# A change to a kernel

A Trainium2 kernel in raw Bass. Each change is traced through the code before it is run; then its result is given, and at the end why.

## The inputs

From the reference program:

~~~python
D_MODEL = 2048
BATCH = 1
SEQ = 256
DEPTH = 2
N_MIXERS = 2
N_ATTN_LAYERS = (DEPTH + 1) // 2
N_SSM_LAYERS = DEPTH // 2
N_HEADS = 16
HEAD_DIM = D_MODEL // N_HEADS
DILATED_GROUPS = ((128, 1), (512, 4), (2048, 16))
N_DGROUPS = len(DILATED_GROUPS)
ATTN_BLOCK = 128
QK_COLS = N_DGROUPS * N_HEADS * HEAD_DIM
V_COLS = N_HEADS * HEAD_DIM
ATTN_IN_COLS = 2 * QK_COLS + V_COLS
SSM_GROUP = 16
SSM_NGROUPS = D_MODEL // SSM_GROUP
SSM_STATE = 64
STEP_MIN = 0.001
STEP_MAX = 0.1
D_FF = 5632
CONV_W = 3
EPS = 1e-6
kernel_name = "hybrid_dilated_attn_s5_convffn_adaln"
~~~

The reference program's inputs, by name, type and shape:

~~~text
x: float32 [1, 256, 2048]
c: float32 [1, 2048]
ada_w: float32 [2, 2048, 12288]
ada_b: float32 [2, 12288]
norm1_g: float32 [2, 2048]
norm2_g: float32 [2, 2048]
attn_w_in: float32 [1, 2048, 14336]
attn_w_out: float32 [1, 2048, 2048]
ssm_w_in: float32 [1, 2048, 2048]
ssm_log_step: float32 [1, 128]
ssm_a_re: float32 [1, 128, 64]
ssm_a_im: float32 [1, 128, 64]
ssm_b_re: float32 [1, 128, 64, 16]
ssm_b_im: float32 [1, 128, 64, 16]
ssm_c_re: float32 [1, 128, 16, 64]
ssm_c_im: float32 [1, 128, 16, 64]
ssm_d: float32 [1, 2048]
ssm_w_gate: float32 [1, 2048, 2048]
ssm_w_out: float32 [1, 2048, 2048]
ffn_w_up: float32 [2, 2048, 11264]
ffn_conv_w: float32 [2, 3, 11264]
ffn_conv_b: float32 [2, 11264]
ffn_w_down: float32 [2, 5632, 2048]
final_norm_g: float32 [2048]
~~~

## The kernel

This version passes the check below. Parts that the changes do not touch are left out, as marked.

~~~python
import functools
import math
from contextlib import ExitStack
import numpy as np
import concourse.bass as bass
from concourse import mybir
F32 = mybir.dt.float32
F32R = mybir.dt.float32r
I32 = mybir.dt.int32
ALU = mybir.AluOpType
ACT = mybir.ActivationFunctionType
AX = mybir.AxisListType
P = 128
D = 2048
T = 256
# ... lines 16 to 21 left out
FB = F // P
HALF = FB // 2
EPS = 1e-6
SG, SC, SP_ = 128, 16, 64
TILES = SG * SP_ // P
# ... lines 27 to 42 left out
class Stream:
    def __init__(self, name, base, blocks_before, slots, uses, count, pieces, ring, tight, ada, sum_due, take_due,
# ... lines 45 to 48 left out
        self.wide = name in WIDE
# ... lines 50 to 148 left out
def build(nc, a, out):
    st = plan()
    ctx = ExitStack()
    with ctx:
# ... lines 153 to 158 left out
        with nc.sbuf_tensor("before", [P, 2 * HALF * T + 2 * KT * T], F32) as before:
            pass
        a_hl, h_hl = sb("a_hl", [HALF, 2, T], F32R), sb("h_hl", [KT, 2, T], F32R)
        a_hi, a_lo, h_hi, h_lo = a_hl[:, :, 0], a_hl[:, :, 1], h_hl[:, :, 0], h_hl[:, :, 1]
# ... lines 163 to 205 left out
        a_flat = before[:, 0:2 * HALF * T]
        h_flat = before[:, 2 * HALF * T:2 * HALF * T + 2 * KT * T]
        ef, _ = cut(a_flat, 8 * T, 4, TILES, 2, 8)
        squares, _ = cut(a_flat, 8 * T, KT, T)
        diag, _ = cut(a_flat, 4 * T, MODB, 32)
        acc_late, _ = cut(a_flat, 4 * T, MODW)
        c_raw, o = cut(a_flat, 24 * T, TILES, 2, SC)
        lam, o = cut(a_flat, o, KT, CHUNK, 4, 2)
        lam_t, o = cut(a_flat, o, 4, 2, SP_)
        t4a, o = cut(a_flat, o, TILES, 4)
        t4b, o = cut(a_flat, o, TILES, 4)
        prep, o = cut(a_flat, o, 14, TILES)
# ... lines 218 to 221 left out
        early += [cut(a_flat, 0, MODW)[0]] + [ada[:, n, :] for n in range(ADA)]
# ... lines 223 to 278 left out
        ps1 = bank("ps1", [1024])
        ps0 = bank("ps0", [512])
# ... lines 281 to 284 left out
        first_ps = [v.rearrange("p (c f) -> p c f", c=MODB) for v in (proj[0][:, 0:MODB * 32], ps1[:, 0:MODB * 32])]
        early_ps = [pout[:, 8:8 + MODB], pout[:, 8 + MODB:8 + 2 * MODB]]
        mean_ps, rstd_ps = pout[:, 0:2], pout[:, T:2 * T]
        e_ps = [ps1[:, q * 512:(q + 1) * 512].rearrange("p (r q a) -> p r q a", r=2, q=4) for q in range(2)]
        k_ps = [pmisc[:, 0:CHUNK * SC], pout[:, 0:CHUNK * SC]]
        y_ps = [ps0, pturn]
# ... lines 291 to 352 left out
        def tails_before(name):
            n = 0
            for s in st.values():
                if s.name == name:
                    return n
                if s.wide and not s.name.startswith(("up", "qkv")):
# ... lines 359 to 381 left out
        def _(sp):
# ... lines 383 to 433 left out
            def ffn(layer):
                w = a["w_up"][layer]
                d = a["w_down"][layer]
                for half, h in enumerate("ab"):
                    u0 = 22 * half
# ... lines 439 to 443 left out
                    weights(f"down{layer}{h}", lambda i, b: d[half, i * st[f"down{layer}{h}"].blocks + b])
# ... lines 445 to 458 left out
        def _(act):
# ... lines 460 to 519 left out
            def spread_lam(g):
                def f(i):
                    act.wait_ge(lam_out, 32)
                    act.dma_start(lamr_d[:, g], lam_d[g].unsqueeze(1).broadcast_to([KT, SC, CHUNK * 512])).then_inc(lamr_out, 16)
# ... lines 524 to 534 left out
            def evacuate(s, i0, hl, m):
                def f(i):
# ... lines 537 to 544 left out
                    if s.wide:
# ... lines 546 to 577 left out
            def out_high(i0, hl):
                def f(i):
                    head = 2 * (i + i0) + hl
                    act.wait_ge(pv_done, head + 1)
                    nc.scalar.activation(a_hi[:, head, :], pout[:, 0:T], ACT.Copy).then_inc(o_hi, 1)
# ... lines 583 to 670 left out
            def up(name, layer, carry):
# ... lines 672 to 681 left out
                def tap2(pl, side):
                    def f(i):
                        pair = pair0 + i * (s.blocks // 2) + pl
                        fb = f0 + i * (s.blocks // 2) + pl
                        if s.wide:
# ... lines 687 to 690 left out
                        nc.scalar.activation(conv[:, pl % 2, side, :], whole[:, side, :] if s.wide else proj[side][:, 0:T],
# ... lines 692 to 694 left out
                        if side == 1:
                            if s.wide:
# ... lines 697 to 701 left out
                def act_high(pl):
                    def f(i):
                        pair = pair0 + i * (s.blocks // 2) + pl
                        dst = pair0 % HALF + i * (s.blocks // 2) + pl
                        act.wait_ge(gated_ready, pair + 1)
                        nc.scalar.activation(a_hi[:, dst, :], gated[:, pl % 2, :], ACT.Copy).then_inc(act_hi, 1)
                    return f
                late = {}
                for pl in range(s.blocks // 2):
                    for side in range(2) if s.wide else ():
                        late.setdefault(4 * pl + 4 + 2 * side, []).append(tail(pl, side))
                    late.setdefault(4 * pl + 4 + s.wide, []).append(tap2(pl, 0))
                    late.setdefault(4 * pl + 6 + s.wide, []).append(tap2(pl, 1))
# ... lines 715 to 789 left out
            def gelu(n):
                def f(i):
# ... lines 792 to 795 left out
                    nc.scalar.activation(a_hi[:, n, :], geluo[:, n % 2, :], ACT.Copy).then_inc(g_hi, 1)
# ... lines 797 to 835 left out
        def _(dve):
# ... lines 837 to 912 left out
            def take_first(q):
# ... lines 914 to 916 left out
                V.tensor_tensor(diag, first_ps[q], lane[:].unsqueeze(1).broadcast_to([P, MODB, 32]), ALU.mult
# ... lines 918 to 922 left out
            def first_scale(half):
                ks = slice(half * KT // 2, (half + 1) * KT // 2)
                dve.wait_ge(mod_ready, 2 * half + 2)
                V.scalar_tensor_tensor(out=hscale[:, ks], in0=mod[:, 0, KT:2 * KT][:, ks], scalar=1.0,
                                       in1=gains[:, 0, ks], op0=ALU.add, op1=ALU.mult).then_inc(scale_made, 1)
                dve.wait_ge(scale_made, half + 1)
# ... lines 929 to 1103 left out
            def softmax(i0, hl):
                def f(i):
# ... lines 1106 to 1110 left out
                    V.scalar_tensor_tensor(out=s0, in0=rel[:, :, P:T], scalar=slope,
                                           in1=ps0[:, 0:NG * P].rearrange("p (g k) -> p g k", g=NG),
                                           op0=ALU.mult, op1=ALU.add).then_inc(s_biased, 1)
                    V.scalar_tensor_tensor(out=s1, in0=rel, scalar=slope,
                                           in1=ps1[:, 0:NG * T].rearrange("p (g k) -> p g k", g=NG),
# ... lines 1116 to 1129 left out
            def out_low(i0, hl):
                def f(i):
                    head = 2 * (i + i0) + hl
                    dve.wait_ge(o_hi, head + 1)
                    V.tensor_tensor(a_lo[:, head, :], pout[:, 0:T], a_hi[:, head, :].bitcast(F32),
# ... lines 1135 to 1153 left out
            def heads(name, i0, carry, keep):
                s = st[name]
                late = {}
                for hl in range(2):
                    for m in range(7) if s.wide else ():
# ... lines 1159 to 1168 left out
            def table(n):
                def f(i):
# ... lines 1171 to 1174 left out
                    for k, t in ((0, tab_a), (1, tab_b)):
                        V.tensor_tensor(t, e[:, 2 + k].unsqueeze(3).broadcast_to([P, 8, 8, 8]),
                                        e[:, k].unsqueeze(2).broadcast_to([P, 8, 8, 8]), ALU.mult).then_inc(tab_link, 1)
# ... lines 1178 to 1182 left out
            def c_powers(n):
                def f(i):
                    done = 8 * n
                    dve.wait_ge(cp_in_s[n % 3], 16 * (n // 3 + 1))
                    for nk, to, k in ((1, 1, 0), (2, 2, 1), (1, 4, 2)):
                        m = nk * 2 * SC
                        c = cp_o[:, n % 3, :, 0:nk, :].rearrange("p q k m -> p q (k m)")
                        for t, r in ((cp_a, 0), (cp_b, 1)):
                            V.tensor_tensor(t[:, :, 0:m], c, power[:, 4 * n:4 * n + 4, k, r:r + 1].broadcast_to([P, 4, m]),
# ... lines 1192 to 1194 left out
                        for x in range(nk):
                            half = lambda t, r: t[:, :, (2 * x + r) * SC:(2 * x + r + 1) * SC]
                            V.tensor_tensor(cp_o[:, n % 3, :, to + x, 0:SC], half(cp_a, 0), half(cp_b, 1), ALU.add)
                            ins = V.tensor_tensor(cp_o[:, n % 3, :, to + x, SC:2 * SC], half(cp_a, 1), half(cp_b, 0),
# ... lines 1199 to 1205 left out
            def b_powers(n):
                def f(i):
# ... lines 1208 to 1210 left out
                    for t, r in ((bp_a, 0), (bp_b, 1)):
                        V.tensor_tensor(t, b, v[:, :, r, :].unsqueeze(2).broadcast_to([P, 4, 2, SP_]),
# ... lines 1213 to 1218 left out
            def residual(name, layer, gate, carry=None, keep=False):
# ... lines 1220 to 1222 left out
                def add(b):
                    def f(i):
# ... lines 1225 to 1229 left out
                        if s.wide:
# ... lines 1231 to 1252 left out
            def up(name, layer, carry):
# ... lines 1254 to 1264 left out
                def taps10(pl, side):
                    def f(i):
# ... lines 1267 to 1272 left out
                        src, made = (whole[:, side], conv2) if s.wide else (proj[side], block_out)
# ... lines 1274 to 1278 left out
                        if side == 1:
                            if s.wide:
# ... lines 1281 to 1287 left out
                for pl in range(s.blocks // 2):
                    for side in range(2):
                        if s.wide:
                            late.setdefault(4 * pl + 4 + 2 * side, []).append(join_halves(pl, side))
                        late.setdefault(4 * pl + 4 + 2 * side + s.wide, []).append(taps10(pl, side))
# ... lines 1293 to 1313 left out
            over_ri = lambda v: v.unsqueeze(1).broadcast_to([P, 2, 4, NCH])
            def spread_k(n):
                def f(i):
                    dve.wait_ge(kb_done, n + 1)
                    wait(dve, y_done, n - 1)
                    V.tensor_tensor(kd[:, n % 2],
                                    k_ps[n % 2].rearrange("p (k o) -> p k o", k=CHUNK).unsqueeze(2).broadcast_to([P, CHUNK, 8, SC]),
                                    own[:].unsqueeze(1).unsqueeze(3).broadcast_to([P, CHUNK, 8, SC]),
                                    ALU.mult).then_inc(kd_made, 1)
                return f
            def turn_in(n):
                def f(i):
# ... lines 1326 to 1336 left out
                    for r in range(2):
                        flat = lambda v: v.rearrange("p q a -> p (q a)")
                        V.tensor_tensor_scan(flat(z[:, r]), flat(magt[:, n % 2]), flat(zin[:, r]), 0.0,
# ... lines 1340 to 1387 left out
        def _(pool):
# ... lines 1389 to 1409 left out
            wide = lambda v, w: v.unsqueeze(2).broadcast_to([P, TILES, w])
# ... lines 1411 to 1418 left out
            link(G.tensor_tensor(t16a, cr, wide(ncim, SC), ALU.mult))
            link(G.tensor_tensor(t16b, ci, wide(cim, SC), ALU.mult))
            link(G.tensor_tensor(cr, cr, wide(cre, SC), ALU.mult))
            link(G.tensor_tensor(cr, cr, t16b, ALU.subtract))
            link(G.tensor_tensor(ci, ci, wide(ncre, SC), ALU.mult))
# ... lines 1424 to 1427 left out
            for re, im in ((e_re, e_im), (ef[:, 2, :, 0, :], ef[:, 3, :, 0, :])):
# ... lines 1429 to 1432 left out
                for lg in range(3):
# ... lines 1434 to 1436 left out
                    link(G.tensor_tensor(ta, ar, wide(pr, w), ALU.mult))
                    link(G.tensor_tensor(tb, ai, wide(pi, w), ALU.mult))
                    link(G.tensor_tensor(re[:, :, w:2 * w], ta, tb, ALU.subtract))
                    link(G.tensor_tensor(ta, ar, wide(pi, w), ALU.mult))
                    link(G.tensor_tensor(tb, ai, wide(pr, w), ALU.mult))
                    link(G.tensor_tensor(im[:, :, w:2 * w], ta, tb, ALU.add))
                    double(pr, pi)
            nothing = zero[:].unsqueeze(2).broadcast_to([P, TILES, 8])
# ... lines 1445 to 1448 left out
            def mix(i0, hl):
                def f(i):
                    head = 2 * (i + i0) + hl
                    pool.wait_ge(rden_ready, head + 1)
                    for n, v in ((0, s0), (1, s1)):
# ... lines 1454 to 1457 left out
                        G.tensor_tensor(v[:, 0, :], v[:, 0, :], small[:, 6 + n:7 + n].broadcast_to([P, P + n * P]),
# ... lines 1459 to 1484 left out
            def up(name, carry):
# ... lines 1486 to 1488 left out
                def low_act(pl):
                    def f(i):
                        pair = pair0 + i * (s.blocks // 2) + pl
                        dst = pair0 % HALF + i * (s.blocks // 2) + pl
                        pool.wait_ge(act_hi, pair + 1)
                        G.tensor_tensor(a_lo[:, dst, :], gated[:, pl % 2, :], a_hi[:, dst, :].bitcast(F32),
# ... lines 1495 to 1509 left out
            def magnitudes(n):
                def f(i):
                    wait(pool, scanned, 2 * (n - 1))
                    G.tensor_tensor(magt[:, n % 2], mag[:, 4 * n:4 * n + 4].unsqueeze(2).broadcast_to([P, 4, NCH]),
                                    not_first[:].unsqueeze(1).broadcast_to([P, 4, NCH]), ALU.mult).then_inc(mag_made, 1)
                return f
            def g_low(n):
                def f(i):
                    pool.wait_ge(g_hi, n + 1)
                    G.tensor_tensor(a_lo[:, n, :], geluo[:, n % 2, :], a_hi[:, n, :].bitcast(F32),
# ... lines 1520 to 1530 left out
            late = {}
            def whole(b):
                def f(i):
                    n = i * s.blocks + b
                    wait(pool, gm_ready, n - 1)
                    G.tensor_tensor(gfull[:, b % 2, :], a_hi[:, n, :].bitcast(F32), a_lo[:, n, :].bitcast(F32),
                                    ALU.add).then_inc(gf_ready, 1)
                return f
            def gate_low(b):
                def f(i):
                    n = i * s.blocks + b
                    pool.wait_ge(gg_hi, n + 1)
                    G.tensor_tensor(h_lo[:, n, :], gmul[:, b % 2, :], h_hi[:, n, :].bitcast(F32),
                                    ALU.subtract).then_inc(gg_lo, 1)
                return f
            for b in range(s.blocks):
                late.setdefault(s.end_of[b] + 3, []).append(whole(b))
                late.setdefault(s.end_of[b] + 6, []).append(gate_low(b))
            carry = run_steps(pool, s.count, s.length, lambda i, j: None, late, carry=sooner(carry, 2), keep=True)
            residual("ssm_out", 3, carry)
            ffn(1, 4)
        @block.tensor
        def _(pe):
            mm = nc.tensor.matmul
            def products(s, hi, lo, ready, cross=False):
                def piece(i, j, signals, cut_at=None, rest=False):
                    b, k0, nk, last = s.pieces[j]
                    n = s.number(i, j)
                    held = s.name in HELD
                    first = isinstance(i, int) and i == 0 and b == 0
                    if k0 == 0 or held:
                        wait(pe, block_out, s.block(i, b) - (1, 2, 2, 3, 2, 1)[min(b, 5) if s.crossed else 0])
                    pe.wait_ge(lo_ready, n + 1)
                    o = home(s, b)
                    carries, rides = b < s.crossed and b % 2 == 0, b < s.crossed and b % 2 == 1
                    both = proj[b % 2][:, :]
                    hl = a_hl if hi is a_hi else h_hl
                    for k in range(cut_at if rest else k0, cut_at if cut_at and not rest else k0 + nk):
                        if first:
                            ready(k + 1)
                        w = slice((k - k0) * P, (k - k0 + 1) * P)
                        end = last and k == k0 + nk - 1
                        if s.wide:
                            if end:
                                mm(o, w_lo[:, j % LAG, w], hi[:, k, :], start=False, stop=False)
                            ins = mm(both, w_hi[:, j % LAG, w], hl[:, k].rearrange("p c t -> p (c t)"), start=(k == 0),
                                     stop=end)
                            if not end:
                                ins = mm(o, w_lo[:, j % LAG, w], hi[:, k, :], start=False, stop=False)
                            continue
                        mm(o, w_hi[:, j % LAG, w], hi[:, k, :], start=(k == (k0 if held else 0) and not rides), stop=False)
                        mm(o, w_hi[:, j % LAG, w], lo[:, k, :], start=False, stop=False)
                        ins = mm(o, w_lo[:, j % LAG, w], hi[:, k, :], start=False, stop=end and not carries)
                    if signals:
                        ins.then_inc(piece_done, signals)
                def f(i, j):
                    if cross == "heads" and isinstance(i, int) and i == 0 and j in (1, 2, 3):
                        if j == 1:
                            piece(i, 2, 0)
                        for n in (1, 3) if j > 1 else ():
                            piece(i, n, 0 if j == 2 else 2 if n == 1 else 1, HEADS - 2, j == 3)
                    elif cross and isinstance(i, int) and i == 0 and j in (1, 2):
                        piece(i, 3 - j, 2 * (j - 1))
                    else:
                        piece(i, j, 1)
                return f
            def sum_part(v, done, *sources):
                for sem_, value in sources:
                    pe.wait_ge(sem_, value)
                wait(pe, mod_ready, done)
                for c in range(MODB):
                    for q in range(4):
                        ins = mm(mod_ps[32 * q:32 * q + 32, c:c + 1], v[:, c * P + 32 * q:c * P + 32 * q + 32], ones[:, 0:1],
                                 start=True, stop=True)
                ins.then_inc(mod_summed, 1)
            def sum_parts(s, late):
                if s.own_part:
                    before = ada_part_done(s.name)
                    def f(i):
                        if s.name.startswith("qkv"):
# ... lines 1611 to 1618 stand in the diff
                    pe.wait_ge(first_sum, 1)
                for b in range(2):
                    ins = mm(mean_ps[:, b:b + 1], sumsq[:, b * P:(b + 1) * P], mean_w[:, 0:1], start=True, stop=not number)
                    if number:
                        ins = mm(mean_ps[:, b:b + 1], last_square[:, b * P:(b + 1) * P], mean_w[:, 0:1], start=False,
                                 stop=True)
                ins.then_inc(mean_ready, 1)
            def spread_root(number):
                pe.wait_ge(norm_link, 5 * (number + 1))
                for b in range(2):
                    ins = mm(rstd_ps[:, b * P:(b + 1) * P], rstd[:, b:b + 1].broadcast_to([P, P]), ident[:],
                             start=True, stop=True)
# ... lines 1631 to 1637 stand in the diff
            for n in range(2 * KT):
                q, k = divmod(n, KT)
                if n == 18:
                    pe.wait_ge(consts_in, 16 * 10)
                    pe.wait_ge(lam_made, 1)
                    flat = lam.rearrange("p n j q r -> p (n j q r)")
                    for h in range(4):
                        ins = nc.tensor.transpose(pmisc[:, h * P:(h + 1) * P], flat[:, h * P:(h + 1) * P], ident[:])
                    ins.then_inc(lam_turned, 1)
                if n == 24:
                    mean(0)
                place, landed_, use, _ = first_place(n)
                pe.wait_ge(landed_, 16 * use)
                columns = place.rearrange("p (c f) -> p c f", c=MODB)
                for g in range(4):
                    rows = slice(32 * g, 32 * g + 32)
                    ins = mm(first_ps[q][rows], cs[:, k:k + 1].broadcast_to([P, 32]), columns[:, :, rows],
                             start=(k == 0), stop=(k == KT - 1))
                ins.then_inc(ada_summed, 1)
            spread_root(0)
            pe.wait_ge(ones_ready, 1)
            pe.wait_ge(lam_copied, 1)
            pe.wait_ge(mod_ready, 2)
            def sum_early(n):
                def f(i):
                    v = (acc[:], acc_late)[n]
                    pe.wait_ge(early_added, KT * (n + 1))
                    for c in range(MODB):
                        for q in range(4):
                            ins = mm(early_ps[n][32 * q:32 * q + 32, c:c + 1], v[:, c * P + 32 * q:c * P + 32 * q + 32],
                                     ones[:, 0:1], start=True, stop=True)
                    ins.then_inc(early_summed, 1)
                return f
            def scores(i0, hl):
                def f(i):
                    head = 2 * (i + i0) + hl
                    pe.wait_ge(block_out, 7 * head + 35)
                    wait(pe, s_biased, 2 * head)
                    for g in range(NG):
                        mm(ps0[:, g * P:(g + 1) * P], qk[:, hl, g, 0:P], qk[:, hl, NG + g, 0:P], start=True, stop=True)
                    for g in range(NG):
                        ins = mm(ps1[:, g * T:(g + 1) * T], qk[:, hl, g, P:T], qk[:, hl, NG + g, :], start=True, stop=True)
                    ins.then_inc(scores_done, 1)
                    wait(pe, v_ready, head)
                    pe.wait_ge(mod_ready, 3 + i + i0 + hl if i0 > 1 else 4)
                    for b in range(2):
                        ins = nc.tensor.transpose(pmisc[:, b * P:(b + 1) * P], v_t[:, b * P:(b + 1) * P], ident[:])
                    ins.then_inc(v_turned, 1)
                return f
            def turn(i0, hl):
                def f(i):
                    head = 2 * (i + i0) + hl
                    pe.wait_ge(mix_ready, 2 * head + 2)
                    wait(pe, p_copied, head)
                    for c, v in enumerate((s0[:, 0, :], s1[:, 0, 0:P], s1[:, 0, P:T])):
                        ins = nc.tensor.transpose(pturn[:, c * P:(c + 1) * P], v, ident[:])
                    ins.then_inc(p_turned, 1)
                return f
            def values(i0, hl):
                def f(i):
                    head = 2 * (i + i0) + hl
                    pe.wait_ge(p_copied, head + 1)
                    pe.wait_ge(v_ready, head + 1)
                    wait(pe, o_lo, head)
                    mm(pout[:, 0:T], v_sb[:, 0, :], p_t[:, 0:T], start=True, stop=False)
                    mm(pout[:, P:T], v_sb[:, 1, :], p_t[:, T:T + P], start=False, stop=True).then_inc(pv_done, 1)
                return f
            s = st["qkv0"]
            late = {13: [sum_early(0)], EARLY_STEPS: [sum_early(1)]}
            sum_parts(s, late)
            carry = run_steps(pe, s.count, s.length, products(s, h_hi, h_lo, h_ready(0)), late, keep=True)
            s = st["qkv1"]
            late = {}
            for head in range(4):
                start = 10 + 7 * head
                late.setdefault(start, []).append(scores(*divmod(head, 2)))
                late.setdefault(start + 8, []).append(turn(*divmod(head, 2)))
                late.setdefault(start + 10, []).append(values(*divmod(head, 2)))
            sum_parts(s, late)
            carry = run_steps(pe, s.count, s.length, products(s, h_hi, h_lo, h_ready(0)), late, carry=carry, keep=True)
            def heads(name, i0, carry, keep):
                s = st[name]
                late = {}
                for hl in range(2):
                    late.setdefault(14 * hl + 14 + 3, []).append(scores(i0, hl))
                    late.setdefault(14 * hl + 14 + 11, []).append(turn(i0, hl))
                    late.setdefault(14 * hl + 14 + 13, []).append(values(i0, hl))
                sum_parts(s, late)
                return run_steps(pe, s.count, s.length, products(s, h_hi, h_lo, h_ready(0)), late, carry=carry, keep=keep)
            over = heads("qkv", 2, carry, True)
            compare, turn_last, values_last = [f for due in sorted(over) for f in over[due]]
            compare()
            def stream(name, hi, lo, ready, cross=False, carry=None, keep=False):
                s = st[name]
                late = {}
                sum_parts(s, late)
                return run_steps(pe, s.count, s.length, products(s, hi, lo, ready, cross), late, carry=carry, keep=keep)
            def ffn(layer, number):
                for half, h in enumerate("ab"):
                    carry = stream(f"up{layer}{h}", h_hi, h_lo, h_ready(number), h == "a", keep=True)
                    carry = stream(f"up{layer}{h}_end", h_hi, h_lo, h_ready(number), carry=carry, keep=True)
                    before = FB * layer + HALF * half
                    stream(f"down{layer}{h}", a_hi, a_lo, lambda k: pe.wait_ge(act_lo, before + k), carry=carry)
            stream("attn_out", a_hi, a_lo, lambda k: pe.wait_ge(o_lo, k), "heads", {2: [turn_last, values_last]})
            norm(1)
            ffn(0, 1)
            norm(2)
            s = s5 = st["ssm_in"]
            late = {}
            def chunk_sums(n):
                def f(i):
                    pe.wait_ge(u_ld[n % 2], 16 * (n // 2 + 1))
                    pe.wait_ge(bp_ld[n % 2], 16 * (n // 2 + 1))
                    wait(pe, turned_in, 2 * (n - 1))
                    for q in range(4):
                        for r in range(2):
                            for g in range(2):
                                rows = slice(g * SP_, (g + 1) * SP_)
                                ins = mm(e_ps[n % 2][rows, r, q, :], bp[rows, n % 2, q, r, :], u_rows[rows, n % 2, q, :],
                                         start=True, stop=True)
                    ins.then_inc(e_done, 1)
                return f
            def kernels_of(n):
                def f(i):
                    pe.wait_ge(bst_ld[n % 2], 16 * (n // 2 + 1))
                    pe.wait_ge(cp_ld[n % 2], 16 * (n // 2 + 1))
                    wait(pe, kd_made, n - 1)
                    for q in range(4):
                        for r in range(2):
                            ins = mm(k_ps[n % 2][32 * q:32 * q + 32].rearrange("p (k o) -> p k o", k=CHUNK),
                                     bst[:, n % 2, q, r, :], cp[:, n % 2, q, 0:CHUNK, r * SC:(r + 1) * SC],
                                     start=(r == 0), stop=(r == 1))
                    ins.then_inc(kb_done, 1)
                return f
            def outputs(n):
                def f(i):
                    pe.wait_ge(kd_made, n + 1)
                    pe.wait_ge(cw_made, n + 1)
                    pe.wait_ge(x_made, n + 1)
                    pe.wait_ge(block_out, s5.block(i, n) + 1)
                    wait(pe, ypre_done, n - 1)
                    y = y_ps[n % 2]
                    for k in range(CHUNK):
                        mm(y[:, k * NCH:T], kd[:, n % 2, k].rearrange("p g o -> p (g o)"),
                           u[:, n % 4, 0:CHUNK - k, :].rearrange("p j a -> p (j a)"), start=(k == 0), stop=False)
                    for j in range(CHUNK):
                        for r in range(2):
                            for q in range(4):
                                ins = mm(y[32 * q:32 * q + 32, j * NCH + 1:(j + 1) * NCH], c_wide[:, n % 2, q, 2 * j + r, :],
                                         xst[:, n % 2, r, q, 0:NCH - 1], start=False, stop=(j == CHUNK - 1 and r == 1))
                    ins.then_inc(y_done, 1)
                return f
            for n in range(KT):
                late.setdefault(2 * n + (4 if n == KT - 1 else 5), []).append(kernels_of(n))
            for n in range(KT):
                late.setdefault(5 if n == 0 else 33 if n == KT - 1 else 2 * n + 4, []).append(chunk_sums(n))
                late.setdefault(2 * n + 7, []).append(outputs(n))
            carry = run_steps(pe, s.count, s.length, products(s, h_hi, h_lo, h_ready(2), True), late, keep=True)
            stream("gate", a_hi, a_lo, lambda k: pe.wait_ge(g_lo, k), carry=sooner(carry, 3))
            stream("ssm_out", h_hi, h_lo, lambda k: pe.wait_ge(gg_lo, k))
# ... lines 1798 to 1803 stand in the diff
    from concourse.bass_utils import run_bass_kernel_spmd as _run
    v = {k: np.asarray(x) for k, x in inputs.items()}
    cols = lambda m: m.reshape(*m.shape[:-1], -1, P)
    blocks = lambda w: w.reshape(w.shape[0] // P, P, w.shape[1] // P, P).transpose(2, 1, 0, 3)
    flat = lambda w: np.ascontiguousarray(w).reshape(*w.shape[:-2], -1)
    L = v["ada_w"].shape[0]
    def states(m):
        m = m.reshape(KT, 4, 2, 2, SP_, SC)
        w = np.zeros((KT, 2, SP_, 4, 2, 2, SC), np.float32)
        for g in range(2):
            w[:, g, :, :, :, g, :] = m[:, :, g].transpose(0, 3, 1, 2, 4)
        return w.reshape(KT, P, 256)
    arrays = {
        "x": v["x"][0].T.reshape(KT, P, T).transpose(1, 0, 2),
        "c": cols(v["c"])[0].T,
        "ada_w": v["ada_w"].reshape(L, KT, P, 12, MODW).transpose(0, 3, 1, 2, 4).reshape(12 * L, KT, P, MODW),
        "ada_b": cols(v["ada_b"]).transpose(2, 0, 1),
        "gains": np.stack([v["norm1_g"][0], v["norm2_g"][0], v["norm1_g"][1], v["norm2_g"][1], v["final_norm_g"]])
        .reshape(5, KT, P).transpose(2, 0, 1),
        "w_in": flat(blocks(v["attn_w_in"][0]).reshape(7, HEADS, P, KT, P).transpose(1, 0, 2, 3, 4)),
        "w_out": flat(blocks(v["attn_w_out"][0])),
        "ssm_w_in": flat(blocks(v["ssm_w_in"][0])),
        "ssm_w_gate": flat(blocks(v["ssm_w_gate"][0])),
        "ssm_w_out": flat(blocks(v["ssm_w_out"][0])),
        "w_up": np.stack([flat(blocks(v["ffn_w_up"][l]).reshape(2, FB, P, KT, P).transpose(1, 0, 2, 3, 4))
                          for l in range(L)]),
        "w_down": np.stack([np.stack([flat(blocks(v["ffn_w_down"][l][h * HALF * P:(h + 1) * HALF * P]))
                                      for h in range(2)]) for l in range(L)]),
        "conv_w": v["ffn_conv_w"].reshape(L, 3, 2, FB, P).transpose(0, 4, 3, 2, 1),
        "conv_b": v["ffn_conv_b"].reshape(L, 2, FB, P).transpose(0, 3, 2, 1),
        "ssm_d": cols(v["ssm_d"])[0].T,
        "ssm_p": np.stack([m.reshape(TILES, P).T for m in (
            v["ssm_a_re"][0], v["ssm_a_im"][0], np.repeat(v["ssm_log_step"][0][:, None], SP_, 1))], 1),
        "ssm_b": np.repeat(np.stack([m.reshape(KT, 4, 2, SP_, SC).transpose(0, 2, 4, 1, 3)
                                     for m in (v["ssm_b_re"][0], v["ssm_b_im"][0])], 4), CHUNK, 2).reshape(KT, P, 512),
        "ssm_bs": states(np.stack([v["ssm_b_re"][0], v["ssm_b_im"][0]], 1)),
        "ssm_c": np.stack([m.reshape(TILES, 2, SC, SP_).transpose(1, 3, 0, 2).reshape(P, TILES, SC)
                           for m in (v["ssm_c_re"][0], v["ssm_c_im"][0])], 2),
    }
    t = np.arange(P)[:, None, None] + P
    dist = t - np.arange(T)[None, None, :]
    dil = np.array([d for _, d in GROUPS])[None, :, None]
    span = np.array([w // d for w, d in GROUPS])[None, :, None]
    seen = (dist >= 0) & (dist % dil == 0) & (dist <= span * dil)
    arrays["rel"] = np.where(seen, -dist, NEG).astype(np.float32)
    slope = 2.0 ** (-8.0 * np.arange(1, HEADS + 1) / HEADS) / SCALE
    arrays["slopes"] = np.tile(slope.astype(np.float32), (P, 1))
    p = np.arange(P)
    arrays["own"] = (p[:, None] // SC == np.arange(8)[None, :]).astype(np.float32)
    arrays["not_first"] = np.tile((np.arange(NCH) > 0).astype(np.float32), (P, 1))
    arrays["ident"] = np.eye(P, dtype=np.float32)
    arrays["lane"] = (p[:, None] % 32 == np.arange(32)[None, :]).astype(np.float32)
    arrays["mean_w"] = np.full((P, P), 1.0 / D, np.float32)
    nc = _bacc.Bacc("TRN2", target_bir_lowering=False, num_devices=1, dynamic_dma_scratch_size=1024)
    aps, maps = {}, {}
    for name, m in arrays.items():
        maps["in_" + name] = m = np.ascontiguousarray(m)
        aps[name] = nc.dram_tensor("in_" + name, m.shape, F32, kind="ExternalInput").ap()
    out = nc.dram_tensor("out", _OUT, F32, kind="ExternalOutput").ap()
    build(nc, aps, out)
    r = _run(nc, [maps], core_ids=[0])
    return r.results[0]["out"].transpose(1, 0, 2).reshape(D, T).T[None]
~~~

## The check

Each version is built for the chip and then run in the instruction-level simulator with its race detector on. The run must end, and the outputs must be finite and agree with the reference within bounds. A version can fail by a data race, a semaphore race, a deadlock, NaN or inf, wrong values, a read of memory that it has not written, or a refusal by the build. The simulator fills memory that was never written with NaN and refuses most reads of bytes that still belong to an earlier tile. The race detector takes semaphore waits and drains, with what follows from them, as order. Queue order serves between TensorE's matmuls and transposes, except in the row-tile case below; on another engine it does not order a compute instruction's write after an earlier compute instruction's read, whatever the distance. It also counts as data races, when nothing orders them, two engines on one PSUM bank and 32-partition quadrant, reads included; two matmuls from different row tiles of one tiling mode into one bank and quadrant; and two Pool instructions in which different Q7 cores both read or both write the same 16 partitions, the cores being counted from each operand's start partition. A wait on an engine's compute instruction covers its earlier compute instructions. Most reads of SBUF or PSUM bytes last written under another tensor's name are refused, padding included.

## Change 1, to the kernel above

~~~diff
--- before.py
+++ after.py
@@ -1611,8 +1611,13 @@
                             pe.wait_ge(v_ready, turned_for_sum(s.name, i))
                         sum_part(sums_of(s), before + i, (ada_used, KT * (before + i - 4) + KT))
                     late.setdefault(s.sum_due, []).append(f)
+            def keep_busy(n):
+                for k in range(n):
+                    mm(ps0[:, :], a_hi[:, k % HALF, 0:P], a_hl[:, k % HALF].rearrange("p c t -> p (c t)"), start=True,
+                       stop=True)
             def mean(number):
                 if number:
+                    keep_busy(4)
                     pe.wait_ge(sumsq_made, (KT - 1) * number)
                     pe.wait_ge(last_squared, number)
                 else:
@@ -1631,7 +1636,10 @@
                 ins.then_inc(rstd_out, 1)
             def norm(number):
                 mean(number)
+                keep_busy(6 if number < 4 else 5)
                 spread_root(number)
+                if number < 4:
+                    keep_busy(8)
             def h_ready(number):
                 return lambda k: pe.wait_ge(norm_lo, KT * number + k)
             pe.wait_ge(cs_ready, 1)
@@ -1798,6 +1806,22 @@
             norm(3)
             ffn(1, 3)
             norm(4)
+            wide, narrow, flat = ps0[:, :], ps1[:, 0:512], lambda k: a_hl[:, k].rearrange("p c t -> p (c t)")
+            for k in range(8):
+                mm(wide, a_hi[:, k, 0:P], flat(k), start=True, stop=True)
+            for k in range(8):
+                mm(narrow[0:32], a_hi[:, k, 0:32], flat(k), start=True, stop=True)
+            for k in range(8):
+                mm(wide[:, 0:T], a_hi[:, k, 0:P], a_hi[:, k, :], start=True, stop=True)
+            for k in range(8):
+                mm(wide, a_hi[:, k, 0:P], a_hi[:, k, 0:1].broadcast_to([P, 512]), start=True, stop=True)
+            for k in range(8):
+                mm(wide[:, 0:T], a_hi[:, k, 0:P], flat(k).rearrange("p (t c) -> p t c", c=2)[:, :, 0], start=True, stop=True)
+            for k in range(8):
+                mm(narrow[0:32, 0:T], a_hi[:, k, 0:32], a_hi[:, k, :], start=True, stop=True)
+            half = a_flat.bitcast(mybir.dt.bfloat16)
+            for k in range(8):
+                mm(wide, half[:, 1024 * k:1024 * k + P], half[:, 1024 * k + 512:1024 * k + 1024], start=True, stop=True)
 _OUT = (P, KT, T)
 def kernel(**inputs):
     import concourse.bacc as _bacc
~~~

### Trace

1. The diff, hunk by hunk.
- Hunk 1 adds `keep_busy(n)`: n matmuls into `ps0[:, :]` (one bank, 512 fp32) with stationary `a_hi[:, k % HALF, 0:P]` and moving `a_hl[:, k % HALF]` flattened to 512 columns. `mean(number)` calls `keep_busy(4)` when number > 0.
- Hunk 2 makes `norm` call `keep_busy` with 6 (5 for number 4) before `spread_root`, and with 8 after it for numbers 1 to 3.
- Hunk 3 appends, after `norm(4)`, seven groups of eight matmuls. They write `ps0` and `ps1[:, 0:512]` (partly only partitions 0:32). Six groups read `a_hi`/`a_hl`; the last reads `half = a_flat.bitcast(mybir.dt.bfloat16)`.
- No semaphore, wait or tile is added or removed.

2. Are the operands of `keep_busy` written under the name `a_hl` before norm(1)? Calls use k = 0..3, 0..5 and 0..7, so blocks 0 to 7, both the hi and lo halves. Attention writes `a_hi[:, head, :]` through `out_high` on ScalarE and `a_lo[:, head, :]` through `out_low` on VectorE, heads 0 to 15. The stream `attn_out` precedes `norm(1)` on the PE queue and waits with `lambda k: pe.wait_ge(o_lo, k)`, called as `ready(k + 1)`, so up to 16. Each lo write itself follows `dve.wait_ge(o_hi, head + 1)`. Blocks 0..7 are therefore complete and visible.

3. The same question for the later norms. Before norm(2), `down0b` waits `act_lo` at `before + k`, with before = 44·0 + 22 and k up to 22; `low_act` waits `act_hi`, so both halves of blocks 0..21 are in. Before norm(3), `gate` waits `g_lo` to 16, and `g_low` waits `g_hi`. Before norm(4), `down1b` waits `act_lo` to 44 + 22 + 22 = 88. All reads under `a_hl` are covered.

4. Can a later writer of `a_hl` overtake these new reads? After norm(1) the next writer is `act_high` of up0a, which waits `gated_ready`. That result comes from up0a's products, whose `piece_done` increment sits on PE instructions queued after `keep_busy(8)`. The Trainium skill's TensorE page states that matmuls start and complete in program order, so the increment covers the earlier reads. After norm(2) the next writer is `gelu`, fed by the y outputs whose `y_done` is incremented later on the PE queue. After norm(3) it is up1a, as for up0a. For norm(4) no later write of `a_hl` is printed.

5. Is `ps0` free when `keep_busy` overwrites all 512 columns? Its attention user is `scores`, read by the softmax instruction that increments `s_biased`. Head 15's `turn` on PE waits `mix_ready` at 32, and Pool's `mix` waits `rden_ready`, which follows the softmax, so the VectorE read is over before `attn_out` ends. The S5 user is `y_ps[0]`, n = 14 the last; `gate` waits all of `g_lo`, which comes after `gelu` of every n. So norm(3) finds it free, and norm(1) and norm(2) precede or follow no open use. Could `mod_ps` lie in this bank? Its definition is in left-out lines. The `scores` code waits `mod_ready` just before the transposes into `pmisc`, not before its `ps0` writes, which points to `pmisc`. The definition of `home` is left out too; the `(1, 2, 2, 3, 2, 1)` offsets suit pairs of blocks sharing the two `proj` banks.

6. Does `keep_busy` disturb the norm results? `mean_ps` and `rstd_ps` are in `pout`, another bank. A `start=True` matmul clears bits only in its own bank and quadrants, and the `ps0` group is never accumulated onto later without a new start: `scores` and `outputs` at k = 0 both use `start=True`. In `outputs` the k = 0 write spans all 256 columns. No value changes.

7. Group by group through hunk 3. Groups 1, 3, 4 and 5 have the stationary [128, 128] and moving 512 or 256 columns: the contiguous row, `a_hi` alone, a zero-step broadcast, and a step-2 view. Outputs are 512 or 256 fp32, within one bank. Groups 2 and 6 use 32 stationary columns and output partitions 0:32 of the first bank of `ps1`. All contract over 128 partitions from partition 0, so no different row tile meets another. The last reader of `ps1` was the turn-in of e_ps; `outputs(15)` waits `x_made`, long before. Blocks 0..7 of `a_hl` are written, by step 3. No later engine reads these banks.

8. The last group: `mm(wide, half[:, 1024 * k:1024 * k + P], half[:, 1024 * k + 512:1024 * k + 1024], ...)`. Where do those bytes lie, and under which name were they last written? `a_flat = before[:, 0:2 * HALF * T]`, so `half` is a view of the tensor `before`, 2·22·256 = 11264 fp32, or 22528 bf16 per partition. The highest index is 1024·7 + 1024 = 8192, in bounds. Bank, width and dtype look legal too.

9. The address: `before` is allocated with 2·HALF·T + 2·KT·T fp32 and released by `pass`; the next line allocates `a_hl` ([HALF, 2, T]) and `h_hl` ([KT, 2, T]), of exactly that total. `a_flat` and `h_flat` are cut at the same division, so `before` overlays them by design. One `a_hl` block is 2·256·4 = 2048 bytes = 1024 bf16, and the index `1024 * k` steps one block, so this group aims at `a_hl` block k.

10. Who wrote these bytes last? Preparation data in `a_flat` (`ef`, `squares`, `diag`, `c_raw`) are early uses under the name `before`. Attention, up0a/b, gelu and up1a/b then wrote the region through `a_hi` and `a_lo`, names of `a_hl`. For k = 0, elements 0..127 of `half` are bytes 0..255 of block 0, last written by `act_high` of up1b as `a_hi[:, 0, :]`; elements 512..1023 are bytes 1024..2047, `a_lo[:, 0, :]`, last written by `low_act`. No printed line rewrites them through `before`. The check refuses most reads of bytes last written under another tensor's name. This read is straight-line code on PE and comes on every schedule.

11. Other possible faults: a NaN in the low 16-bit halves read as bf16 would come only after the refusal. The 32-column and strided float32r forms might meet a build rule; the Trainium skill mentions float32r matmuls of partial M as run, and forbids none of these forms.

12. Weighing: steps 2 to 7 show no race, no new wait and no wrong value. The fault in step 10 is certain if execution reaches the end of PE's stream: the bf16 view reads through `before` what `a_hl` wrote. The smaller risk is a build refusal of an operand form, which would come earlier. The forecast is a refused read of another tensor's bytes.

Verdict before the run: it reads memory that it has not written, or goes out of bounds (chance of passing: 5 in 100).

### Result

The version read memory that it had not written, or went out of bounds.

~~~text
RuntimeError: Attempt to read data for sbuf tensor before (id: 6) accessed memory that's potentially conflicting with
  - a_hl (line 154, 
~~~

## Trying a fix

Step 10 found it: "tensor before (id: 6)" is reached through `half`, and `a_hl` is the name that wrote the bytes last. The message is cut after "line 154". The repair must reach them through `a_hl`, taking only the upper bf16 halves.

~~~diff
--- before.py
+++ after.py
@@ -1820,7 +1820,7 @@
             for k in range(8):
                 mm(narrow[0:32, 0:T], a_hi[:, k, 0:32], a_hi[:, k, :], start=True, stop=True)
-            half = a_flat.bitcast(mybir.dt.bfloat16)
+            half = lambda k: flat(k).bitcast(mybir.dt.bfloat16).rearrange("p (t c) -> p t c", c=2)[:, :, 1]
             for k in range(8):
-                mm(wide, half[:, 1024 * k:1024 * k + P], half[:, 1024 * k + 512:1024 * k + 1024], start=True, stop=True)
+                mm(wide, half(k)[:, 0:P], half(k), start=True, stop=True)
 _OUT = (P, KT, T)
 def kernel(**inputs):
~~~

Both operands now carry the name `a_hl`, and blocks 0 to 7 were written under it. The eight bf16 matmuls keep 128 stationary and 512 moving columns; element 2·511 + 1 = 1023 stays inside the block. Upper halves of finite fp32 words are finite, bar rounding. Semaphores and space are unchanged. The remaining risk is a refused bitcast of the flattened view or of the stepped bf16 operand, which seems small. Chance of passing: 86 in 100.

The patched version passed the check.

The message names `before`, and the passing run agrees, though the patch also changes which elements the group reads; it was not run on a chip. The order and the outputs are untouched, so the patch only quiets the check over data already in place. It gives up the group's unit-step bf16 operands for step-2 ones. The "must" in "must reach them through `a_hl`, taking only the upper bf16 halves" goes too far: the message objects to the name alone.

## Why change 1 failed

The deciding rule comes from the check: most reads of bytes last written under another tensor's name are refused, whatever their address and bounds. Before the change, the printed lines of this phase reached the region only as `a_hi`, `a_lo` or `a_hl`, so reader and writer shared a name.

By the code only the checker objects to the read: the data were already written and waited for, and the results go to `ps0`, which no later printed line reads. No chip run is shown.

The trace in hindsight. The forecast of the trace was right, and step 10 decided it. The recount holds: 22528 bf16 per partition, highest bound 8192, 1024 elements per 2048-byte block, 88 for `act_lo`.

Step 5 rested on a guess that `mod_ps` lies outside `ps0`, since its definition, like that of `home`, is left out. Step 11 left open a build refusal of the 32-column and strided forms. The failing version got as far as a simulated read, and the patched version keeps those groups and passes, so that doubt is settled for this build and simulator.

To carry over. When an added operand is cut from a tensor whose space was handed on to another, check which name last wrote those bytes, even if the address and bounds are right.
